# A change to a kernel

A Trainium2 kernel in raw Bass. Each change is traced through the code before it is run; then its result is given, and at the end why.

## The inputs

From the reference program:

~~~python
D_MODEL = 1024
BATCH = 1
SEQ = 512
DEPTH = 1
CHUNK = 64
N_META = 16
EPS = 1e-6
POOL_WIDTH = 512
POOL_GROUPS = 4
POOL_GROUP_DIM = POOL_WIDTH // POOL_GROUPS
POOL_WINDOWS = (2, 4, 8, 16)
GLA_HEADS = 4
GLA_DK = 64
GLA_DV = 128
GLA_KEY = GLA_HEADS * GLA_DK
GLA_VAL = GLA_HEADS * GLA_DV
GLA_GATE_RANK = 16
GLA_TAU = 16.0
D_FF = 4 * D_MODEL
IN_SIZES = (POOL_WIDTH, GLA_KEY, GLA_KEY, GLA_VAL, GLA_VAL, GLA_GATE_RANK, D_MODEL, D_MODEL)
N_IN = sum(IN_SIZES)
IN_SPLITS = [int(s) for s in np.cumsum(IN_SIZES)[:-1]]
MEM_LEN = 256
D_MIX = D_MODEL
D_RWKV = D_MIX // 2
D_CONV = D_MIX - D_RWKV
RWKV_HEAD = 64
RWKV_HEADS = D_RWKV // RWKV_HEAD
CONV_WIDTH = 31
DECAY_LORA = 64
AAA_LORA = 64
MV_LORA = 32
GATE_LORA = 128
XA_HEADS = 4
XA_HEAD_DIM = D_MODEL // XA_HEADS
D_FF_2 = -(-8 * D_MODEL // (3 * 256)) * 256
RMS_EPS = 1e-6
LN_EPS = 1e-5
GN_EPS = 64e-5
DECAY_SCALE = math.exp(-0.5)
N_RWKV_COLS = 3 * D_RWKV + DECAY_LORA + AAA_LORA + GATE_LORA
def setup_inputs(seed=0):
    out = dict(first_inputs(seed))
    for name, value in second_inputs(seed + 1).items():
        if name != "x":
            out[name + "_2"] = value
    return out
def setup_inputs(seed=0):
    import zlib
    import numpy as np
    out = dict(_drawn_inputs(seed))
    spreads = {}
    factors = {'b_gate': 3.307, 'gla_norm': 2.672, 'conv_ln_b_2': 4.667, 'k_k_2': 5.777, 'lnx_b_2': 5.768}
    for name, (base, spread) in spreads.items():
        noise = np.random.default_rng([zlib.crc32(name.encode()), seed]).standard_normal(out[name].shape)
        drawn = base * np.exp(spread * noise) if base else spread * noise
        out[name] = __import__('jax').numpy.asarray(drawn.astype(out[name].dtype))
    for name, factor in factors.items():
        out[name] = (out[name] * factor).astype(out[name].dtype)
    return out
~~~

## The kernel

This version passes the check below. Parts that the changes do not touch are left out, as marked.

~~~python
import concourse.bass as bass
from concourse import mybir
from contextlib import ExitStack
import math
P = 128
UNIT = 2048
DECAY = math.exp(-0.5)
CSH = 26
LAST = {1: 30, 2: 30, 3: 30 - CSH}
PFIRST = 3
TURNS_2 = """
aaaallaaasasxaxxXaXaaxXxXsxxxXnnnnXsXXlnsyyyyYnnYnyYnnnnnnYYnnnnsnnyyyYlYnlYnnnnnnsnnlnnsnnnnwtnltttwt
ttlltttwwtltttttwwttwwttttttttttlttttttltltttvttttlvvvllbbbbSbSzlzzzbZZbbbZZlbbbzzzNzNSlZNZZZNNNlSrr
rRRNrrrNRRRNNrrNNNRSNNNNNRRNNNNNSNNlNNNNllSNNSNNNNlN
# ... lines 15 to 24 stand in the diff
        ("conv_ln_g_2", 4), ("conv_ln_b_2", 4), ("w0_2", 4), ("a0_2", 4), ("k_k_2", 4), ("k_a_2", 4),
# ... lines 26 to 48 left out
def unit_list():
    u = []
    def t(tag, w, r0, nk, cols, width=128, kind="T"):
        u.append((tag, w, r0, nk, tuple(cols), width, kind))
    def pair(tag, w, c0, n, nk=8, r0=0):
        for i in range(n):
            t(tag, w, r0, nk, (c0 + 256 * i, c0 + 256 * i + 128))
    t("a", "w_in", 0, 8, (0, 128), 128, "K")
    t("a", "w_in", 0, 8, (256, 384))
    pair("k", "w_in", 768, 1)
# ... lines 59 to 65 stand in the diff
    pair("ga", "w_in", 2064, 4)
    pair("gb", "w_in", 3088, 4)
# ... lines 68 to 73 left out
    for i in range(7):
        t("p", "w_in_first_2", 0, 8, [1024 + 128 * P_ORDER[2 * i + j] for j in range(2)])
        if i == PFIRST - 1:
            for c in range(4):
# ... lines 78 to 83 stand in the diff
    pair("wq", "wq_2", 0, 4)
    pair("xo", "wo_2", 0, 4)
    for g in range(3):
# ... lines 87 to 89 left out
        pair("dn", "w_down_2", 0, 4, nt, 1024 * g)
    return u
# ... lines 92 to 98 stand in the diff
        self.new, self.sems, self.total, self.value = new, {}, {}, {}
    def up(self, sem, key, by=1):
        self.total[sem] = self.total.get(sem, 0) + by
        self.value[key] = (sem, self.total[sem])
        return self.handle(sem), by
# ... lines 104 to 115 left out
class Eng:
    def __init__(self, raw, letter, book, value):
        self.raw, self.letter, self.book, self.value, self.seen = raw, letter, book, value, {}
    def wait_ge(self, *keys):
        for key in keys:
            if key is None or self.value is None:
                continue
            sem, n = self.value[key]
            if n > self.seen.get(sem, 0):
                self.seen[sem] = n
                self.raw.wait_ge(self.book.handle(sem), n)
    def up(self, *key):
        stage = key[1] if key[0] == "mm" else key[0]
        return self.book.up(self.letter + "_" + stage.split(".")[0], key)
    def landed(self, sem, *key):
        return self.book.up("d_" + sem, key, 16)
    def mm(self, out_, l, x, start=True, stop=True):
# ... lines 133 to 135 left out
    def act(self, out_, in_, fn, scale=1.0, bias=0.0):
        return self.raw.activation(out_, in_, fn, bias=bias, scale=scale)
    def cp(self, out_, in_, scale=1.0):
        return self.raw.activation(out_, in_, mybir.ActivationFunctionType.Copy, scale=scale)
    def tt(self, out_, a, b, o):
        return self.raw.tensor_tensor(out_, a, b, o)
# ... lines 142 to 145 left out
    def stt(self, out_, a, s, b, o1, o2):
        return self.raw.scalar_tensor_tensor(out=out_, in0=a, scalar=s, in1=b, op0=o1, op1=o2)
    def dma(self, dst, src):
        return self.raw.dma_start(dst, src)
class Plan:
    def __init__(self):
        self.steps, self.bank, self.before = [], {}, {}
# ... lines 153 to 155 left out
        self.bgs, self.pace, self.rate, self.weight = [], {}, 1, {}
        self.unit, self.loaded, self.cut = 0, set(), set()
        self.turns, self.names, self.acts, self.seen = None, {}, 0, 0
        self.base = {}
        for n, u in enumerate(UNITS):
            self.base.setdefault(u[0], []).append(n)
    def put(self, *step):
        self.acts += 1
        self.steps.append(step)
    def take(self, pool, *key):
        b = self.pools[pool].pop(0)
        self.bank[key], self.before[key] = b, self.user.get(b)
        self.user[b] = key
    def rel(self, pool, *key):
        self.pools[pool].append(self.bank[key])
# ... lines 171 to 174 left out
    def mark(self, *key):
        self.acts += 1
        self.done.add(key)
    def has(self, *keys):
        return all(k in self.done for k in keys)
# ... lines 180 to 209 left out
    def drain(self, *gs):
        while any(g in self.bgs for g in gs) if gs else self.bgs:
            self.step(1)
    def begin(self, *gs):
        self.bgs += gs
    def load(self, n):
        if n < len(UNITS) and n not in self.loaded:
            self.loaded.add(n)
            self.put("load", n)
    def split(self, n):
        if n < len(UNITS) and n not in self.cut:
            self.cut.add(n)
            self.put("split", n)
    def next_unit(self, tag, ahead=True):
        n = self.unit
        self.unit += 1
        assert UNITS[n][0] == tag, (UNITS[n], tag)
        self.load(n)
        self.load(n + 1)
        self.split(n)
        if ahead:
            self.split(n + 1)
            self.load(n + 2)
        return n
    def tile(self, n, j, i, meta=False):
        tag = UNITS[n][0]
        what = "mw" if meta else "mm"
        if meta:
            self.take("D", "t." + tag + "_m", i)
        self.take("D", "t." + tag, i)
        self.put(what, n, j, i, 0)
        self.step(mid=True)
        self.put(what, n, j, i, 1)
        self.put("ev." + tag, i)
        if meta:
            self.rel("D", "t." + tag + "_m", i)
        self.rel("D", "t." + tag, i)
        self.step()
    def rows(self, n, i, name):
# ... lines 249 to 254 left out
    def pair(self, n, i0):
        tag = UNITS[n][0]
        for j in range(2):
            self.take("D", "t." + tag, i0 + j)
        for k in range(UNITS[n][3]):
            self.put("ko", n, i0, k)
# ... lines 261 to 266 left out
    def cols(self, name, pool="D"):
# ... lines 268 to 270 left out
    def spread(self, name, pool="D"):
        self.take(pool, name + ".s")
        self.put("spread", name)
        self.rel(pool, name + ".s")
def schedule():
    pl = Plan()
    put, mark, has = pl.put, pl.mark, pl.has
# ... lines 278 to 389 left out
        K = ("t.a" if h else "t.a_m", 2 + j)
# ... lines 391 to 412 left out
    bgp, bgm = bg_pool(), bg_mem()
    pl.begin(bgp, bgm)
    pl.pace[bgm] = 2
# ... lines 416 to 424 left out
        pl.tile(n, j, j, meta=True)
# ... lines 426 to 428 left out
    pl.drain(bgm)
    pl.two_bank_sets()
    pl.begin(bg_gla())
    for uu in range(2):
        n = pl.next_unit("v")
        pl.rows(n, 4, "m")
        for i in range(4):
# ... lines 436 to 459 stand in the diff
                pl.tile(n, j, 2 * uu + j)
        mark(tag)
    pl.drain()
    pl.one_bank_set()
    for uu in range(2):
# ... lines 465 to 473 left out
    for uu in range(1, 4):
        n = pl.next_unit("wo")
        for j in range(2):
            pl.tile(n, j, 2 * uu + j)
    put("gfg")
    def early():
# ... lines 480 to 492 stand in the diff
    ahead_ = early()
    for g in range(4):
        for uu in range(4):
            n = pl.next_unit("f1")
            i0 = 8 * g + 2 * uu
# ... lines 498 to 515 left out
        for uu in range(4):
# ... lines 517 to 560 left out
    def bg_conv():
# ... lines 562 to 580 left out
        for i in range(4):
            put("conv.sq", i)
# ... lines 583 to 589 stand in the diff
        for i in range(5):
            if i < 4:
                put("conv.scale", i)
# ... lines 593 to 732 left out
    def bg_mem2():
# ... lines 734 to 743 left out
        for uu in range(4):
# ... lines 745 to 748 left out
            for mt in range(2):
                pl.take("D", "t.vm", n, mt)
                for k in range(0, 8, 2):
                    put("rows", n, mt, "mem", k, k + 2)
                    if k == 6:
                        put("ev.vm", n, mt)
# ... lines 755 to 762 stand in the diff
            yield
        for uu in range(2):
            n = pl.next_unit("wa")
# ... lines 766 to 783 left out
    pl.follow(TURNS, c=bg_conv(), g=bg_conv_pool(), p=bg_prep(), h=bg_head(0), i=bg_head(1), f=bg_fin(), o=bg_out(), m=bg_mem2())
    due = 3
    for uu in range(2, 7):
# ... lines 787 to 819 left out
    def passes(tag, stat, tiles, nk, weave):
        i0 = 4 if tag != "dn" else 20
        for q in range(4):
            pl.take("D", "t." + tag, i0 + q)
        def part(q, h, k0=0, k1=nk):
            put("mh", *tiles[q], i0 + q, h, k0, k1)
# ... lines 826 to 842 left out
    def ahead(what, name, h, *ks):
# ... lines 844 to 854 left out
                    put("mh", *tiles[q], 4 + q, h, k, k + nk // (1 + h))
# ... lines 856 to 967 left out
    pl.follow(TURNS_2, a=bg_pass("wb", [(n, q) for q in range(4)], 4), s=bg_stat("o2.rs", "x3.rs"),
              x=bg_sum("o2", "o2.rs", 0), X=bg_operand("o2", 0), y=bg_sum("o2", "o2.rs", 1), Y=bg_operand("o2", 1),
              n=bg_next("wq", wq0), l=bg_weights(wq0, gu0 + 4), w=bg_tiles("wq", wq0 + 2, xo0, 4), t=bg_att(),
              v=bg_tiles("xo", xo0 + 1, xo0 + 2, 2), b=bg_pass("xo", [(xo0 + 2 + q // 2, q % 2) for q in range(4)], 8),
              S=bg_stat("xo.rs", "x4.rs"), z=bg_sum("xo", "xo.rs", 0), Z=bg_operand("xo", 0),
              r=bg_sum("xo", "xo.rs", 1), R=bg_operand("xo", 1), N=bg_next("gu", gu0))
    pl.turns_to_end()
    pl.unit = gu0 + 2
# ... lines 976 to 983 left out
        for uu in range(4 if g < 2 else 2):
# ... lines 985 to 998 left out
def program(nc, wstream, vecs, cf, cu, xT, metaT, memT, pmix, gup, wlr, wau, gupg, out, x2s, kvs):
    f32, f32r, u8 = mybir.dt.float32, mybir.dt.float32r, mybir.dt.uint8
    ALU, ACT = mybir.AluOpType, mybir.ActivationFunctionType
    MUL, ADD, SUB, MAX, MIN, POW = ALU.mult, ALU.add, ALU.subtract, ALU.max, ALU.min, ALU.pow
    pl = schedule()
    ctx = ExitStack()
    with ctx:
        def sb(name, shape, dt=f32):
            return ctx.enter_context(nc.sbuf_tensor(name, shape, dt))
        raw = [sb(f"raw{i}", [P, UNIT]) for i in range(2)]
        WH = [sb(f"wh{i}", [P, UNIT], f32r) for i in range(2)]
        WL = [sb(f"wl{i}", [P, UNIT], f32r) for i in range(2)]
# ... lines 1011 to 1021 stand in the diff
        cuts = [0, 8, 24, 34, 47, 55, 75]
# ... lines 1023 to 1046 left out
        def F(s, n=512):
            return ZF[:, place(s):place(s) + n]
        def R(s, n=512):
            return ZR[:, place(s):place(s) + n]
# ... lines 1051 to 1054 left out
        def vec(name, i=0):
            c = vcol(name) + i
            return V[:, c:c + 1]
# ... lines 1058 to 1077 left out
        def ps(*key):
            return banks[pl.bank[key]]
        def half(x, h):
            return x[:, 256 * h:256 * h + 256]
        def freed(*key):
            k = pl.before[key]
            if k and k[0] in ("fin.y1", "fin.yc"):
                return k[0:2]
            if k and k[0] in DIRECT:
                return DIRECT[k[0]]
            if k and k[0] == "xr.t":
                return ("xr.s", k[1][0:2], 7, 1)
            return k
# ... lines 1091 to 1093 left out
        RS528 = U[:, RS0:RS0 + 528]
# ... lines 1095 to 1101 stand in the diff
        xv = xT.rearrange("(k p) t -> p k t", p=P)
# ... lines 1103 to 1105 left out
        los = nc.dram_tensor("lo_scratch", (len(PIECES) * P, 1024), f32, kind="Internal").ap()
# ... lines 1107 to 1113 stand in the diff
        def a_ap(i):
# ... lines 1115 to 1126 left out
        Dm = [F(55), F(56)]
# ... lines 1128 to 1134 stand in the diff
        km_ap = [F(47 + i // 2)[:, (i % 2) * 256:(i % 2) * 256 + 256] for i in range(8)]
        vm_ap = [[F([51, 58, 59, 60][c])[:, mt * 256:mt * 256 + 256] for c in range(4)] for mt in range(2)]
        AC = [F(48 + i) for i in range(8)]
        def gate_parts(i, h):
            n0, n1 = ((16, 528), (0, 16))[h]
            if h:
                return n0, n1, sm[:, 32 * i:32 * i + 16], sm[:, 32 * i + 16:32 * i + 32]
# ... lines 1142 to 1150 stand in the diff
        def mem2_src(k):
# ... lines 1152 to 1154 left out
        def o_hl(i):
            return R(32 + i), R(40 + i if i < 7 else 63)
        def xr_hl(name, i):
# ... lines 1158 to 1164 stand in the diff
        def head_bufs(hp, hh):
# ... lines 1166 to 1178 left out
        sg, at, TC, TD, kkv, kp, Pp, nB = F(38), F(39), F(65), F(66), F(67), F(69), F(0), F(1)
# ... lines 1180 to 1228 left out
        def operand(tag, i, k, h=1):
            if tag in ("a", "k", "q", "v", "r", "ga", "gb"):
                xh, xl = xw(k)
                return xh[:, 16:528], xl[:, 16:528], ("in.x", k)
            if tag == "po":
                return R(34 + k), R(39 + k), ("in.mx", k)
            if tag == "go":
                return R(62 + k), R(29 + k), ("in.os", k)
            if tag == "wo":
                return R(8 + k), R(16 + k), ("in.m", k)
            if tag == "f1":
                return R(24 + k), R(32 + k), ("ffn.u", k)
            if tag == "f2":
                return R(40 + k), R(48 + k), ("ffn.h", i // 8 * 8 + k)
            if tag in ("cv", "p"):
                return R(8 + k), R(16 + k), ("mid.x", k)
            if tag == "wa":
# ... lines 1246 to 1254 stand in the diff
            if tag == "xo":
                return (*o_hl(k), ("att.o", k // 2, k % 2))
            if tag == "gu":
                return (*xr_hl("xo", k), ("xr.x", "xo", k, h))
            return R(32 + k), R(40 + k), ("swi.h", i // 8 * 8 + k)
# ... lines 1260 to 1268 left out
        def both(step):
            def pair(hp, *more):
                for hh in range(2):
                    step(hp, hh, *more)
# ... lines 1273 to 1277 left out
        def tensor(e):
            def dense(n, j, b, k, x, N, done=None, c0=0):
                _, _, _, nk, _, w, _ = UNITS[n]
                b = b[0:w, c0:c0 + N]
                c = (j * nk + k) * w
                lh, ll = WH[n % 2][:, c:c + w], WL[n % 2][:, c:c + w]
                xh, xl, key = x
                e.wait_ge(("w.hi", n, min(c // 1024, len(cut_list(n)) - 1)) if n in EARLY else None,
                          ("w.lo", n, min(c // 1024, len(cut_list(n)) - 1)), key)
                e.mm(b, lh, xh, start=(k == 0), stop=False)
                e.mm(b, lh, xl, start=False, stop=False)
                t = e.mm(b, ll, xh, start=False, stop=(k == nk - 1))
                if done and k == nk - 1:
                    t.then_inc(*e.up("mm", *done))
            def mm(n, j, i, half):
                tag, nk = UNITS[n][0], UNITS[n][3]
                K = ("t." + tag, i)
# ... lines 1295 to 1301 stand in the diff
                if k == 0 and h == 0:
                    e.wait_ge(freed(*K))
                if k == 0 and h == 1 and tag not in ("wq", "gu"):
# ... lines 1305 to 1307 left out
            def mh(n, j, i, h, k0, k1):
                for k in range(k0, k1):
                    part(n, j, i, k, h)
            def koh(n, i0, k, h):
# ... lines 1312 to 1319 left out
            def lr():
# ... lines 1321 to 1341 left out
            def mw(n, j, i, h):
                for k in range(8):
                    wide(n, j, i, k, h)
            def kw(n, i0, k):
# ... lines 1346 to 1361 left out
            def kt(n, j, i, k):
# ... lines 1363 to 1366 left out
            def ko(n, i0, k):
                tag = UNITS[n][0]
                for j in range(2):
# ... lines 1370 to 1376 stand in the diff
                K = ("t." + UNITS[n][0], n, i)
                b = ps(*K)
                if k0 == 0:
                    e.wait_ge(freed(*K))
                for k in range(k0, k1):
# ... lines 1382 to 1384 left out
                    e.wait_ge(("w.hi", n, k // 4) if n in EARLY else None, ("w.lo", n, k // 4), key)
# ... lines 1386 to 1390 left out
            def cols(s):
# ... lines 1392 to 1401 left out
            def spread(s):
                n = STAT[s][3]
                b, o = ps(s + ".s"), tn_of(s)
                e.wait_ge(freed(s + ".s"), (s + ".rt",))
                for i in range(nt_of(s)):
                    t = e.mm(b[:, i * 128:i * 128 + n], o[:, i:i + 1].to_broadcast([n, 128]), ident[0:n, 0:n])
                t.then_inc(*e.up("mm", s + ".s"))
            def idle(m):
                e.wait_ge(freed("idle"))
                for i in range(m):
                    e.mm(ps("idle")[:, 0:256], WH[0][:, 0:128], half(R(32), 0))
            def gla_gate(i, h):
# ... lines 1414 to 1484 left out
            def mix(g):
                e.wait_ge(freed("in.mx", g), ("in.pool", g), ("in.pm",))
                e.mm(ps("in.mx", g)[:, :], pmx[:, g * 128:(g + 1) * 128], F(43 + g)).then_inc(*e.up("mm", "in.mx", g))
# ... lines 1488 to 1496 left out
                e.mm(ps("prep.w", hp)[:, :], wau_sb[0:64, hs], F(36)[0:64, :]).then_inc(*e.up("mm", "prep.w", hp))
                e.wait_ge(freed("prep.a", hp))
                e.mm(ps("prep.a", hp)[:, :], wau_sb[64:128, hs], F(36)[64:128, :]).then_inc(*e.up("mm", "prep.a", hp))
# ... lines 1500 to 1516 left out
                halves(ps("prep.n", hp), TC, blk2).then_inc(*e.up("mm", "prep.n", hp))
            def prep_kn(hp):
                e.wait_ge(freed("prep.kn", hp), ("prep.pw", hp))
                per_head(ps("prep.kn", hp), tn[:, 36:44]).then_inc(*e.up("mm", "prep.kn", hp))
# ... lines 1521 to 1524 left out
                turn(ps("prep.vt", hp), F(VS[hp])).then_inc(*e.up("mm", "prep.vt", hp))
            def prep_turn(hp, c):
                e.wait_ge(freed("prep.t", hp, c), ("prep." + ("nB", "K", "P")[c], hp))
                turn(ps("prep.t", hp, c), (nB, F(KS[hp]), Pp)[c]).then_inc(*e.up("mm", "prep.t", hp, c))
# ... lines 1529 to 1658 left out
            def fin_y(hp):
# ... lines 1660 to 1669 left out
            def fin_var(hp):
                e.wait_ge(freed("fin.var", hp), ("fin.sq", hp))
                halves(ps("fin.var", hp), ND, blk2).then_inc(*e.up("mm", "fin.var", hp))
            def fin_rs(hp):
                e.wait_ge(freed("fin.rs", hp), ("fin.pw", hp))
                per_head(ps("fin.rs", hp), tn[:, 44:52]).then_inc(*e.up("mm", "fin.rs", hp))
            def fin_g(hp):
# ... lines 1677 to 1692 left out
            def att_out(g, d):
                b = ps("att.o", g, d)
                e.wait_ge(freed("att.o", g, d), ("att.t", g, 1), ("kv.v",))
                for mt in range(2):
                    t = e.mm(b[:, :], vm_ap[mt][g][:, d * 128:(d + 1) * 128], F(28 + 2 * (g % 2) + mt),
# ... lines 1698 to 1704 stand in the diff
                "prep.turn": prep_turn, "head.a": head_a, "head.pk": head_pk, "head.rt": head_rt, "head.qt": head_qt,
                "head.aa": head_aa, "head.tz": head_tz, "head.x": head_x, "head.z": head_z, "head.px": both(head_px),
                "head.gh": both(head_gh), "fin.y1": fin_y1, "fin.m": fin_m, "fin.n": fin_n, "fin.s": fin_s, "fin.yc": fin_yc, "fin.y": fin_y,
# ... lines 1708 to 1710 left out
        def scalar(e):
# ... lines 1712 to 1721 left out
            def split(n):
                for c, (a, b) in enumerate(cut_list(n)):
                    e.wait_ge(("w.in", n), used(n - 2))
                    e.cp(WH[n % 2][:, a:b], raw[n % 2][:, a:b]).then_inc(*e.up("w.hi", n, c))
# ... lines 1726 to 1740 left out
            def spread(s):
                acc, _, _, n, _, _, _, dst = STAT[s]
                if s + ".s" in DIRECT:
                    return
                e.wait_ge(("mm", s + ".s"), *BEFORE_SPREAD.get(s, []))
                e.cp(dst, ps(s + ".s")[:, 0:(nt_of(s) - 1) * 128 + n]).then_inc(*e.up(s + ".s"))
            def gla_gate(i, h):
# ... lines 1748 to 1790 left out
            def gla_out(i):
                for h in (2 * i, 2 * i + 1):
                    e.wait_ge(("mm", "gla.o", h), ("mm", "gla.kt", 1))
# ... lines 1794 to 1799 left out
            def mix(g):
                e.wait_ge(("mm", "in.mx", g), ("in.pool", 3))
# ... lines 1802 to 1809 stand in the diff
                e.act(F(39 + i), F(34 + i), ACT.Sigmoid).then_inc(*e.up("in.rsg", i))
            def ev_ga(i):
                T = (TMP, TMP2)[i % 2]
                e.wait_ge(("t.ga", i))
                e.act(T, T, ACT.Sigmoid).then_inc(*e.up("in.gs", i))
            def ev_gb(i):
                e.wait_ge(("t.gb", i))
                e.act(F(i), F(i), ACT.Sigmoid).then_inc(*e.up("in.gb", i))
            def og(h):
                e.wait_ge(("in.og", h), ("mm", "gla.o", 3))
                e.cp(R(62 + h), F(OS[h])).then_inc(*e.up("in.oh", h))
# ... lines 1821 to 1881 left out
            def prep_gates(hp):
# ... lines 1883 to 1885 left out
                e.act(at, ps("prep.a", hp)[:, :], ACT.Tanh, bias=hv[:, 4 + hp:5 + hp],
                      scale=0.5).then_inc(*e.up("prep.a", hp))
# ... lines 1888 to 1935 left out
            def fin_mu(hp):
                e.wait_ge(("mm", "fin.mu", hp))
                e.act(ND, ps("fin.mu", hp)[:, :], ACT.Square).then_inc(*e.up("fin.sq", hp))
                e.cp(M2, ps("fin.mu", hp)[:, :]).then_inc(*e.up("fin.mu", hp))
            def fin_g(hp):
                e.wait_ge(("fin.g", hp))
# ... lines 1942 to 1948 stand in the diff
            def ev_wb(i):
                e.wait_ge(("t.wb", i))
                for h in range(2):
                    squares(f"o2.rs{h}", i, half(YS[i], h))
            def evh_wb(i, h):
                e.wait_ge(("t.wb" if h else "t.wb.0", i))
# ... lines 1955 to 1961 stand in the diff
                                                 (("t.p", 13),), (("p.w", 12),), (("p.w", 13),)][k // 2])
                e.cp(mem2_hl(k)[0], mem2_src(k), scale=vec("mem_norm_g_2", k)).then_inc(*e.up("mem.h2", k))
            def xr_a(name, k, h):
                tag, _, new, _, g = XR[name]
                e.wait_ge(("xr.s", name, k, h), ("mm", tag + ".0", 7))
                e.cp(half(xr_hl(name, k)[0], h), half(F(k), h),
                     scale=vec("norm_gains_2", g + k)).then_inc(*e.up("xr.h", name, k, h))
                squares(f"{new}{h}", k, half(F(k), h))
            def att_score(h, tt):
                c = 16 * (h % 2) + 4 * tt
                e.wait_ge(("att.mx", h, tt), ("mm", "t.wb", 7))
# ... lines 1973 to 2025 left out
        def vector(e):
            def lo(key, dst, src, hi, *of):
                e.wait_ge(of)
                e.tt(dst, src, rb(hi), SUB).then_inc(*e.up(*key))
            def lo_scaled(key, dst, src, s, hi, *of):
                e.wait_ge(of)
                e.stt(dst, src, s, rb(hi), MUL, SUB).then_inc(*e.up(*key))
# ... lines 2033 to 2035 left out
            def split(n):
                if n in EARLY:
                    return
                for c, (a, b) in enumerate(cut_list(n)):
                    lo(("w.lo", n, c), WL[n % 2][:, a:b], raw[n % 2][:, a:b], WH[n % 2][:, a:b], "w.hi", n, c)
# ... lines 2041 to 2069 left out
            def cols(s):
# ... lines 2071 to 2089 left out
            def ev_v(n, i):
                uu = n - pl.base["v"][0]
# ... lines 2092 to 2111 left out
            def gla_gate(i, h):
# ... lines 2113 to 2171 left out
            def mix(g):
# ... lines 2173 to 2238 left out
            def x2(i):
                e.wait_ge(("mid.a.s",), ("mid.a.sq", i), ("mid.b.sq", i), ("mid.xh", i), ("mid.x", i))
                e.stt(F(i), F(i), vec("norm_final", i), RA, MUL, MUL).then_inc(*e.up("mid.x2", i))
            def tap_v(i, tap):
# ... lines 2243 to 2251 left out
                else:
                    e.wait_ge(("conv.v", i, tap - 1), ("mm", "t.p", 13) if i > 1 else None)
                    e.stt(CO[i], src, w_, acc, MUL, ADD).then_inc(*e.up("conv.acc", i))
            def conv_join():
                e.wait_ge(("conv.acc", 3), ("conv.g", 3, 30))
                e.tt(CO[3], CO[3], CP, ADD).then_inc(*e.up("conv.j"))
            def conv_mean():
                e.wait_ge(("mm", "conv.mean"))
                for i in range(3):
                    e.tt(CO[i], CO[i], ps("conv.mean")[:, :], SUB).then_inc(*e.up("conv.mt", i))
                e.tt(CO[3], CO[3], ps("conv.mean")[:, :], SUB).then_inc(*e.up("conv.mean"))
            def conv_scale(i):
# ... lines 2264 to 2271 stand in the diff
                e.ts(hv[:, 4:8], V[:, a0:a0 + 4], 0.5, MUL)
# ... lines 2273 to 2279 left out
            def p_mix(i):
                f, x = P_ORDER[i], F(PSLOT[P_ORDER[i]])
                e.wait_ge(("p.s", i))
                e.stt(x[:, 1:512], ZB[i % 2][:, 0:511], vec("mu_first_2", f), x[:, 1:512], MUL, ADD).then_inc(*e.up("p.w", i))
# ... lines 2284 to 2378 left out
            def fin_y(hp):
# ... lines 2380 to 2382 left out
            def fin_var(hp):
                e.wait_ge(("mm", "fin.var", hp))
                e.ts(tn[:, 44:52], ps("fin.var", hp)[:, 0:8], 1.0 / 64, MUL, s2=64e-5, o2=ADD).then_inc(*e.up("fin.var", hp))
            def fin_rs(hp):
                e.wait_ge(("mm", "fin.rs", hp), ("fin.mu", hp))
                e.stt(M2, M2, vec("lnx_g_2", hp), ps("fin.rs", hp)[:, :], MUL, MUL).then_inc(*e.up("fin.rs", hp))
            def fin_g(hp):
                e.wait_ge(("fin.rs", hp), ("prep.bo", hp))
                e.stt(M2, M2, vec("lnx_b_2", hp), F(VS[hp]), ADD, ADD).then_inc(*e.up("fin.t5", hp))
                e.wait_ge(("mm", "fin.g", hp), ("fin.t5", hp))
                e.tt(M2, M2, ps("fin.g", hp)[:, :], MUL).then_inc(*e.up("fin.g", hp))
                lo(("fin.out", hp), R(VS[hp]), M2, R(RO[hp]), "fin.oh", hp)
            def cat(i):
                lo(("cat", i), cat_hl(i)[1], F(47 + i), cat_hl(i)[0], "cat.h", i)
            def ev_wb(i):
                e.wait_ge(("mm", "t.wb", i), ("t.wa", i), ("fin.out", 3))
                e.tt(YS[i], ps("t.wb", i)[:, :], WP[i], ADD).then_inc(*e.up("t.wb", i))
            def evh_wb(i, h):
# ... lines 2401 to 2418 stand in the diff
                e.ts(vm_out[mt], ps("t.vm", n, mt)[:, 0:256], tn_of("mem.rs")[:, mt:mt + 1],
                     MUL).then_inc(*e.up("t.vm", n, mt))
            def xr_a(name, k, h):
# ... lines 2422 to 2425 left out
                e.wait_ge(("mm", f"{stat}{h}.s"), (f"{stat}{h}.sq", k), (tag if h or k < 4 else tag + ".0", k))
                e.stt(z, y, vec("norm_gains_2", g + k), sp, MUL, MUL).then_inc(*e.up("xr.a", name, k, h))
# ... lines 2428 to 2469 left out
            def end_b(_, i, h):
                if i % 2 == 0:
                    e.wait_ge(("end.a", i, h), ("xr.s", "xo", i, 1), ("xr.h", "xo", i, 1), ("x4.rs1.sq", i))
                    e.tt(half(F(i), h), half(F(i), h), half(AC[i], h), ADD).then_inc(*e.up("end.b", i, h))
            run(e, {
# ... lines 2475 to 2480 left out
                "conv.mean": conv_mean, "conv.scale": conv_scale, "conv.out": conv_out, "pset": pset, "ev.p": ev_p,
                "p.mix": p_mix, "prep.gates": prep_gates, "prep.scan": prep_scan,
# ... lines 2483 to 2489 stand in the diff
            })
        def gpsimd(e):
            def add_squares(s, n):
                if n and not (n == 7 and s in LATE):
                    acc, tmps = STAT[s][0], STAT[s][1]
                    e.wait_ge((s + ".sq", n), (s + ".acc", n - 1) if n > 1 else (s + ".sq", 0))
# ... lines 2496 to 2499 left out
            def cols(s):
# ... lines 2501 to 2544 left out
            def fin_var(hp):
                power(tn[:, 44:52], ("fin.pw", hp), "fin.var", hp)
            def ev_wb(i):
                for h in range(2):
                    add_squares(f"o2.rs{h}", i)
            def evh_wb(i, h):
                add_squares(f"o2.rs{h}", i)
            def mem_x(k):
                add_squares("mem.rs", k)
# ... lines 2554 to 2588 left out
        def sync(e):
            def load(n):
                sz = unit_size(UNITS[n])
                o = sum(unit_size(u) for u in UNITS[:n]) * P
                if n >= 2:
                    e.wait_ge(("w.hi" if n - 2 in EARLY else "w.lo", n - 2, len(cut_list(n - 2)) - 1),
                              ("mm", "t.v", n - 2, 4) if UNITS[n - 2][0] == "v" else None)
                e.dma(raw[n % 2][:, 0:sz],
                      wstream[o:o + P * sz].rearrange("(p n) -> p n", n=sz)).then_inc(*e.landed(f"w{n % 2}", "w.in", n))
# ... lines 2598 to 2606 left out
            def split(n):
                if n not in EARLY:
                    return
                for c, (a, b) in enumerate(cut_list(n)):
                    p = PIECES.index((n, c))
                    e.wait_ge(used(n - 2), ("early.out", p))
                    e.dma(rb(WL[n % 2][:, a:b]), los[p * P:p * P + P, :]).then_inc(*e.landed(f"wl{n % 2}{c}", "w.lo", n, c))
# ... lines 2614 to 2641 left out
            def x2(i):
# ... lines 2643 to 2648 left out
            def x2r():
                e.wait_ge(("mid.x2o", 7), ("fin.out", 3), ("mm", "fin.y", 3))
                for i in range(8):
                    e.dma(F(i), x2v[:, i, :]).then_inc(*e.landed(f"x{i}", "o2.xd", i))
            def mem_in():
                e.wait_ge(("in.x", 7), ("in.rs.sq", 7), ("mm", "t.lr", 0))
                e.dma(mraw.rearrange("p (k t) -> p k t", t=256),
                      memT.rearrange("(k p) t -> p k t", p=P)).then_inc(*e.landed("mem", "mem.in"))
            def mem_in2():
                for j, f in enumerate((56, 57, 47, 48)):
                    if j < 2:
                        e.wait_ge(("mid.hc", 2 + j))
                    else:
# ... lines 2662 to 2679 stand in the diff
                    e.dma(F([51, 58, 59, 60][c]), kvs[(4 + c) * P:(5 + c) * P, :]).then_inc(*e.landed("kvv", "kv.v"))
            def end_b(_, i, h):
                e.wait_ge(("end.b", i, h))
                e.dma(half(ov[:, i, :], h), half(F(i), h)).then_inc(*e.landed("out", "end.out", i, h))
# ... lines 2684 to 2713 left out
    for tag, w, r0, nk, cols, width, kind in unit_list():
# ... lines 2715 to 2734 left out
    M, H = {}, {"le": s % 64 <= t, "lt": s % 64 < t, "eq": s % 64 == t}
# ... lines 2736 to 2780 left out
~~~

## The check

Each version is built for the chip and then run in the instruction-level simulator with its race detector on. The run must end, and the outputs must be finite and agree with the reference within bounds. A version can fail by a data race, a semaphore race, a deadlock, NaN or inf, wrong values, a read of memory that it has not written, or a refusal by the build. The simulator fills memory that was never written with NaN and refuses most reads of bytes that still belong to an earlier tile.

## Change 1, to the kernel above

~~~diff
--- before.py
+++ after.py
@@ -15,10 +15,10 @@
 """
 TURNS = """
 ...pp.p..p....pg.pgg.pgg.gpg.pppc.g.ppccc.ccg.gpcgpg.hhcccgcghgcghc.ghgg.chccchcgggg..hccchgg.h.cpch
-gcgp.gpghpchcc.c.ch.gccg.hcpg.cpgmcphc..cpph.ppgcghpcp.hg.hpcphgiicmchmmmffgpmmpcmiiccpmmiiggpmiciii
-fcccpfgmgmfpmmfcmmfpgcfpimcfippfimmcimmpcpfgcpmcpcfhifiihpmfimchhmpighhigchmgmpcggifhcgicchcgphfmmmm
-gmfgpcfgffcmmgfcmhcgpfhgmgppfhcfpmpcmcpmchcpfhcfpfhhpfihificfmiiicichhiicihichcffffffficifiicfoioooi
-foifofofoiifofoofoofifoioffffoofffoofoffofofofoofoooffoooooooo
+gcgp.gpghpchcc.c.ch.gccg.hcpg.cpgmcphc..cpph.ppgcghpcp.hg.hpcphmgiicmchmmmffgpmmpcmiicmcpmmiigmgpmic
+imiifmcccmpfgmgmfpmmfcmmfpgcmfpimcfipmpfimmcimmpcpfmgcpmcpcmfhimfiimhpmfimchhmpigmhhmigchmgmpcgmgimf
+hcgmiccmhcmgphfmmmmgmfgpmcfmgffcmmgfcmhcgpmfhgmgppfmhcfpmpcmcpmchcmpfhmcfpmfhmhpfmihmifimcfmiiicmich
+hmiicimhichmcfffmffffmicifmiicfoioooifoifofofoiifofoofoofifoioffffoofffoofoffofofofoofoooffoooooooo
 """
 VECS = [("norm_mix", 8), ("pool_scale", 4), ("b_gate", 2), ("gla_norm", 4), ("norm_ffn", 8), ("norm_final", 8),
         ("mem_norm_g_2", 8), ("norm_gains_2", 48), ("mu_first_2", 14), ("conv_w_2", 124), ("conv_b_2", 4),
@@ -59,7 +59,6 @@
     pair("q", "w_in", 512, 1)
     for i in range(2):
         t("v", "w_in", 0, 8, (1024 + 256 * i,), 256, "M")
-    pair("km", "wkv_2", 0, 4)
     for i in range(2):
         t("po", "w_pool_out", 0, 4, [512 * i + 128 * j for j in range(4)])
     pair("r", "w_in", 1536, 2)
@@ -78,6 +77,7 @@
                 t("cv", "w_in_first_2", 0, 8, (128 * c, 512 + 128 * c))
     for i in range(4):
         t("vm", "wkv_2", 0, 8, (1024 + 256 * i,), 256, "M")
+    pair("km", "wkv_2", 0, 4)
     for half, tag in enumerate(("wa", "wb")):
         for i in range(2):
             t(tag, "w_out_2", 512 * half, 4, [512 * i + 128 * j for j in range(4)])
@@ -92,7 +92,7 @@
 def unit_size(u):
     return u[3] * len(u[4]) * u[5]
 UNITS = unit_list()
-EARLY = [n for n, u in enumerate(UNITS) if u[0] in ('cv', 'vm', 'wa', 'wb', 'wq') or u[0] == "p" and UNITS[n - 2][0] in ("p", "cv")]
+EARLY = [n for n, u in enumerate(UNITS) if u[0] in ('cv', 'vm', 'km', 'wa', 'wb', 'wq') or u[0] == "p" and UNITS[n - 4][0] in ("p", "cv")]
 PIECES = [(n, c) for n in EARLY for c in range(2)]
 class Book:
     def __init__(self, new):
@@ -436,24 +436,17 @@
             pl.rows(n, i, "x")
             if uu == 0 and i == 1:
                 pl.cols("mem.rs")
-            if uu == 0 and i == 2:
-                pl.spread("mem.rs")
+            if uu == 1:
+                pl.drain(bgp)
+                pl.take("D", "in.mx", i)
+                put("mix", i)
+                pl.rel("D", "in.mx", i)
         mark("v", uu)
-    pl.drain(bgp)
-    for uu in range(4):
-        n = pl.next_unit("km")
-        for j in range(2):
-            if j == 0:
-                pl.take("D", "in.mx", uu)
-                put("mix", uu)
-                pl.rel("D", "in.mx", uu)
-            pl.tile(n, j, 2 * uu + j)
     for uu in range(2):
         n = pl.next_unit("po")
         for j in range(4):
             pl.tile(n, j, 4 * uu + j)
-    pl.rate = 2
-    for tag, cnt in (("r", 2), ("ga", 4), ("gb", 4)):
+    for tag, cnt, pl.rate in (("r", 2, 3), ("ga", 4, 3), ("gb", 4, 2)):
         for uu in range(cnt):
             n = pl.next_unit(tag)
             for j in range(2):
@@ -480,13 +473,13 @@
         t = 0
         while True:
             for p in range(len(PIECES)):
-                if int(1.15 * p) == t - 4:
+                if p == t - 4:
                     put("early.out", p)
             for p in range(len(PIECES)):
-                if int(1.15 * p) == t:
+                if p == t:
                     put("early.in", p)
             for p in range(len(PIECES)):
-                if int(1.15 * p) == t - 3:
+                if p == t - 3:
                     put("early", p)
             t += 1
             yield
@@ -583,7 +576,7 @@
             yield
         pl.cols("conv.n", "M")
         yield
-        while not has(("vm", 3, 1)):
+        while not has(("vm", 3, 1), ("prep", 3)):
             yield
         pl.spread("conv.n", "M")
         yield
@@ -755,8 +748,25 @@
                         pl.rel("D", "t.vm", n, mt)
                         mark("vm", uu, mt)
                     yield
+        pl.spread("mem.rs", "M")
+        yield
+        for uu in range(4):
+            n = pl.next_unit("km", ahead=False)
+            pl.split(n + 1)
+            pl.load(n + 2)
+            yield
+            for j in range(2):
+                i = 2 * uu + j
+                pl.take("D", "t.km", i)
+                for k in range(0, 8, 2):
+                    put("mk", n, j, i, k, k + 2)
+                    if k == 6:
+                        put("ev.km", i)
+                        pl.rel("D", "t.km", i)
+                        mark("km", uu, j)
+                    yield
     def bg_out():
-        while not has(("conv",), ("vm", 3, 1)):
+        while not has(("conv",), ("km", 3, 1)):
             yield
         for i in range(4):
             put("cat", i)
@@ -1011,11 +1021,10 @@
         V = sb("vecs_sb", [P, NV + 34])
         C = sb("cf_sb", [P, NCF])
         U = sb("cu_sb", [P, NCU], u8)
-        mh = sb("mh", [P, 8, 16])
+        MR = sb("mr", [P, 256])[:, :]
+        mh, sm, km16 = MR[:, 0:128].rearrange("p (k t) -> p k t", t=16), MR[:, 128:192], MR[:, 192:256]
         msq = sb("msq", [P, 16])
         mrs = sb("mrs", [P, 16])
-        sm = sb("sm", [P, 64])
-        km16 = sb("km16", [P, 64])
         x_raw_m = mh
         tn = sb("tn", [P, 64])
         dsm3 = sb("dsm3", [P, 24])
@@ -1095,7 +1104,7 @@
         RS512 = U[:, RS0 + 528:NCU]
         lrs, vmeta, gup_sb, khm, wlr_sb = F(70, 528), F(33), F(72)[:, 0:256], F(72)[:, 256:512], F(71)[:, 256:512]
         ACC, TMP, RSTD, TMP2 = F(66), F(67), F(68), F(69)
-        RA, MR = F(63), F(38)[:, 256:512]
+        RA = F(63)
         cu_raw, pmx = F(55, NCU), F(54)
         gfg, hv, omu, hka = V[:, NV:NV + 8], V[:, NV + 8:NV + 16], V[:, NV + 16:NV + 30], V[:, NV + 30:NV + 34]
         rc4 = tn[:, 0:4]
@@ -1107,7 +1116,7 @@
         def early_slot(p):
             return 8 + 4 * (p % 4)
         mraw = F(0, 2048)
-        kv_out = [F(73), F(74), F(50)]
+        km_out = [F(40)[:, 0:256], F(40)[:, 256:512]]
         vm_out = [F(51)[:, 256:512], F(40)[:, 0:256]]
         ident = mat("ident")
         blk2 = c64(mat("blk"))[:, :, 0:1]
@@ -1128,7 +1137,7 @@
         WP = [F(i) for i in (51, 45, 46, 56, 57, 58, 42, 43)]
         SC = [F(62 + z) for z in range(4)]
         ZC = [F(47, 2168)[:, 542 * i:542 * (i + 1)] for i in range(4)]
-        CS = [64, 44, 22, 23]
+        CS, CR = [64, 44, 22, 23], [38, 39, 49, 50]
         CO, CP = [F(i) for i in CS], F(58)
         ZB = [F(42), F(43)]
         wau_sb, gupg_sb = F(40), F(41)
@@ -1142,9 +1151,6 @@
             return n0, n1, F([57, 62][i]), F([58, 63][i])
         def mem_src(k):
             return mraw[:, k * 256:(k + 1) * 256]
-        def mem_hl(k):
-            ks = slice((k % 2) * 256, (k % 2) * 256 + 256)
-            return R(4 + k // 2)[:, ks], R(k // 2)[:, ks]
         def mem2_hl(k):
             ks = slice((k % 2) * 256, (k % 2) * 256 + 256)
             return R([28, 68, 42, 43][k // 2])[:, ks], R([56, 57, 47, 48][k // 2])[:, ks]
@@ -1158,7 +1164,7 @@
             return R(16 + i), R([52, 53, 54, 55, 56, 57, 61, 62][i] if name == "o2" else 24 + i)
         XR = {"o2": ("t.wb", "o2.rs", "x3.rs", 8, 16), "xo": ("t.xo", "xo.rs", "x4.rs", 24, 32)}
         def cat_hl(i):
-            return R(CS[i]), R(47 + i)
+            return R(CS[i]), R(CR[i])
         def prep_bufs(hp):
             z = hp % 3
             return (*[F(i) for i in [(3, 5, 7, 2), (4, 6, 52, 59), (21, 72, 73, 74)][z]], dsm3[:, 8 * z:8 * z + 8])
@@ -1246,9 +1252,7 @@
                 return (*cat_hl(k), ("cat", k))
             if tag == "wb":
                 return R(RO[k]), R(VS[k]), ("fin.out", k)
-            if tag == "km":
-                return (*mem_hl(k), ("mem.x", k))
-            if tag == "vm":
+            if tag in ("vm", "km"):
                 return (*mem2_hl(k), ("mem.x2", k))
             if tag == "wq":
                 return (*xr_hl("o2", k), ("xr.x", "o2", k, h))
@@ -1295,7 +1299,13 @@
                 if half == 0:
                     e.wait_ge(freed(*K))
                 for k in range(nk // 2) if half == 0 else range(nk // 2, nk):
-                    dense(n, j, ps(*K), k, operand(tag, i, k), 256 if tag == "km" else 512, K)
+                    dense(n, j, ps(*K), k, operand(tag, i, k), 512, K)
+            def mk(n, j, i, k0, k1):
+                K = ("t.km", i)
+                if k0 == 0:
+                    e.wait_ge(freed(*K))
+                for k in range(k0, k1):
+                    dense(n, j, ps(*K), k, operand("km", i, k), 256, K)
             def part(n, j, i, k, h):
                 tag = UNITS[n][0]
                 K = ("t." + tag, i)
@@ -1370,7 +1380,7 @@
                     K = ("t." + tag, i0 + j)
                     if k == 0:
                         e.wait_ge(freed(*K))
-                    dense(n, j, ps(*K), k, operand(tag, i0 + j, k), 256 if tag == "km" else 512, K)
+                    dense(n, j, ps(*K), k, operand(tag, i0 + j, k), 512, K)
             def rows(n, i, name, k0=0, k1=8):
                 if name == "m":
                     return meta_rows(n, i)
@@ -1698,7 +1708,7 @@
                              start=(mt == 0), stop=(mt == 1))
                 t.then_inc(*e.up("mm", "att.o", g, d))
             run(e, {
-                "mm": mm, "idle": idle, "lr": lr, "mw": mw, "kw": kw, "kt": kt, "ko": ko, "mh": mh, "koh": koh, "rows": rows, "cols": cols, "spread": spread, "gla.gate": gla_gate,
+                "mm": mm, "idle": idle, "lr": lr, "mw": mw, "kw": kw, "kt": kt, "ko": ko, "mh": mh, "koh": koh, "mk": mk, "rows": rows, "cols": cols, "spread": spread, "gla.gate": gla_gate,
                 "gla.score": gla_score, "gla.turn": gla_turn, "gla.turnm": gla_turnm, "gla.state0": gla_state0,
                 "gla.state": gla_state, "gla.out": gla_out, "mix": mix, "conv.mean": conv_mean,
                 "prep.gates": prep_gates, "prep.norm": prep_norm, "prep.kn": prep_kn, "prep.vmm": prep_vmm,
@@ -1802,8 +1812,6 @@
                 e.cp(R(34 + g), ps("in.mx", g)[:, :], scale=vec("pool_scale", g)).then_inc(*e.up("in.mxh", g))
             def ev_po(i):
                 e.wait_ge(("mm", "t.po", i))
-                if i == 7:
-                    e.wait_ge(("kv.out", 1), ("kv.out", 2), ("kv.out", 3))
                 e.cp(F(43 + i), ps("t.po", i)[:, :]).then_inc(*e.up("t.po", i))
             def ev_r(i):
                 e.wait_ge(("t.r", i))
@@ -1942,7 +1950,7 @@
                 e.cp(R(RO[hp]), M2).then_inc(*e.up("fin.oh", hp))
             def cat(i):
                 e.wait_ge(("conv.res", i))
-                e.cp(cat_hl(i)[0], F(47 + i)).then_inc(*e.up("cat.h", i))
+                e.cp(cat_hl(i)[0], F(CR[i])).then_inc(*e.up("cat.h", i))
             def ev_wa(i):
                 e.wait_ge(("mm", "t.wa", i), ("conv.res", 3), ("p.w", 13))
                 e.cp(WP[i], ps("t.wa", i)[:, :]).then_inc(*e.up("t.wa", i))
@@ -1955,7 +1963,6 @@
                 squares(f"o2.rs{h}", i, half(YS[i], h))
             def mem_x(k):
                 e.wait_ge(("mem.in",))
-                e.cp(mem_hl(k)[0], mem_src(k), scale=vec("mem_norm_g_2", k)).then_inc(*e.up("mem.h", k))
                 squares("mem.rs", k, mem_src(k))
             def mem_x2(k):
                 e.wait_ge(("mem.in2", k // 2), *[(("mm", "head.rt", 0, 0), ("mm", "head.rt", 0, 1)),
@@ -2264,8 +2271,8 @@
                 e.wait_ge(("conv.n.s",), ("conv.n.sq", i), ("conv.mean",))
                 e.stt(CO[i], CO[i], vec("conv_ln_g_2", i), F(51), MUL, MUL).then_inc(*e.up("conv.x", i))
             def conv_out(i):
-                e.wait_ge(("conv.sg", i), ("conv.x", i), ("mm", "t.vm", pl.base["vm"][3], 1))
-                e.stt(F(47 + i), CO[i], vec("conv_ln_b_2", i), F(45 + i % 2), ADD, MUL).then_inc(*e.up("conv.res", i))
+                e.wait_ge(("conv.sg", i), ("conv.x", i))
+                e.stt(F(CR[i]), CO[i], vec("conv_ln_b_2", i), F(45 + i % 2), ADD, MUL).then_inc(*e.up("conv.res", i))
             def pset():
                 w0, a0, mu, ka = vcol("w0_2"), vcol("a0_2"), vcol("mu_first_2"), vcol("k_a_2")
                 e.ts(hv[:, 0:4], V[:, w0:w0 + 4], 0.5, MUL)
@@ -2401,18 +2408,11 @@
                 K = ("t.wb" if h else "t.wb.0", i)
                 e.wait_ge(("mm", *K), ("t.wa", i), ("fin.out", 3))
                 e.tt(half(YS[i], h), half(ps("t.wb", i), h), half(WP[i], h), ADD).then_inc(*e.up(*K))
-            def mem_x(k):
-                e.wait_ge(("mem.rs.sq", k))
-                lo_scaled(("mem.x", k), mem_hl(k)[1], mem_src(k), vec("mem_norm_g_2", k), mem_hl(k)[0], "mem.h", k)
             def mem_x2(k):
                 lo_scaled(("mem.x2", k), mem2_hl(k)[1], mem2_src(k), vec("mem_norm_g_2", k), mem2_hl(k)[0], "mem.h2", k)
-            def kv_tile(t):
-                if t >= 6:
-                    e.wait_ge(("kv.out", t // 2 - 3))
-                return half(kv_out[t // 2 % 3], t % 2)
             def ev_km(i):
-                e.wait_ge(("mm", "t.km", i), ("mem.rs.s",))
-                e.tt(kv_tile(i), ps("t.km", i)[:, 0:256], MR, MUL).then_inc(*e.up("t.km", i))
+                e.wait_ge(("mm", "t.km", i), ("mem.rs.s",), ("kv.out", i // 2 - 1, i % 2) if i >= 2 else ("kv.out", 7, 1) if i == 0 else None)
+                e.tt(km_out[i % 2], ps("t.km", i)[:, 0:256], MR, MUL).then_inc(*e.up("t.km", i))
             def ev_vm(n, mt):
                 uu = n - pl.base["vm"][0]
                 e.wait_ge(("mm", "t.vm", n, mt), ("mem.rs.rt",), ("kv.out", 3 + uu, mt) if uu else None)
@@ -2483,7 +2483,7 @@
                 "prep.decay": prep_decay, "prep.norm": prep_norm, "prep.kn": prep_kn, "prep.rk": prep_rk, "prep.v": prep_v, "prep.scale": prep_scale, "prep.shift": prep_shift,
                 "head.a": both(head_a), "head.pk": both(head_pk), "head.rt": both(head_rt),
                 "head.qt": both(head_qt), "head.x": both(head_x), "head.z": both(head_z), "fin.y1": fin_y1, "fin.m": both(fin_m), "fin.n": both(fin_n), "fin.s0": fin_s0, "fin.s": fin_s,
-                "fin.y": fin_y, "fin.var": fin_var, "fin.rs": fin_rs, "fin.g": fin_g, "cat": cat, "ev.wb": ev_wb, "evh.wb": evh_wb, "mem.x": mem_x, "mem.x2": mem_x2,
+                "fin.y": fin_y, "fin.var": fin_var, "fin.rs": fin_rs, "fin.g": fin_g, "cat": cat, "ev.wb": ev_wb, "evh.wb": evh_wb, "mem.x2": mem_x2,
                 "ev.km": ev_km, "ev.vm": ev_vm, "ev.wq": ev_wq,
                 "att.score": att_score, "att.out": att_out, "xr.a": xr_a, "xr.b": xr_b, "ev.gu": ev_gu, "ev.dn": ev_dn,
                 "evh.dn": evh_dn, "end.a": end_a, "end.b": end_b,
@@ -2662,18 +2662,16 @@
                         e.wait_ge(("conv.m", 0, 30), ("conv.acc", 1))
                     e.dma(F(f).rearrange("p (k t) -> p k t", t=256),
                           memT[256 * j:256 * j + 256, :].rearrange("(k p) t -> p k t", p=P)).then_inc(*e.landed(f"me{j}", "mem.in2", j))
-            def kv_store(p, *last):
-                e.wait_ge(last)
-                e.dma(kvs[p * P:p * P + P, :], kv_out[p % 3]).then_inc(*e.landed(f"kvo{p % 3}", "kv.out", p))
             def ev_km(i):
-                if i % 2:
-                    kv_store(i // 2, "t.km", i)
+                p, j = i // 2, i % 2
+                e.wait_ge(("t.km", i))
+                e.dma(kvs[p * P:p * P + P, 256 * j:256 * j + 256], km_out[j]).then_inc(*e.landed(f"kvm{j}", "kv.out", p, j))
             def ev_vm(n, mt):
                 p = 4 + n - pl.base["vm"][0]
                 e.wait_ge(("t.vm", n, mt))
                 e.dma(kvs[p * P:p * P + P, 256 * mt:256 * mt + 256], vm_out[mt]).then_inc(*e.landed(f"kvv{mt}", "kv.out", p, mt))
             def kvr():
-                e.wait_ge(("kv.out", 1), ("kv.out", 2), ("kv.out", 3), ("kv.out", 7, 0), ("kv.out", 7, 1), ("mm", "t.wa", 7), ("t.wb", 7))
+                e.wait_ge(("kv.out", 3, 0), ("kv.out", 3, 1), ("kv.out", 7, 0), ("kv.out", 7, 1), ("mm", "t.wa", 7), ("t.wb", 7))
                 e.dma(F(47, 2048).rearrange("p (s n) -> p s n", n=512),
                       kvs[0:512, :].rearrange("(s p) n -> p s n", p=P)).then_inc(*e.landed("kvk", "kv.k"))
                 for c in range(4):
~~~

### Trace

1. Hunks in order.
- TURNS: more `m` turns.
- unit_list: the `km` pair moves from after `v` to after `vm`. EARLY gains `km`, and the `p` test looks four units back.
- schedule: `spread("mem.rs")` leaves phase 1; `mix` moves into the second `v` unit; rates 3, 3, 2; early pieces come one per turn.
- bg_conv also holds for `("prep", 3)`. bg_mem2 gains `spread("mem.rs", "M")` and the km tiles. bg_out holds for `("km", 3, 1)`.
- `MR` is a new tensor [P,256], with `mh`, `sm`, `km16` as views of it. `km_out` is the two halves of F(40). `CR = [38, 39, 49, 50]`; `mem_hl` is removed.
- `cat_hl` low half is R(CR[i]); km operands come from `mem2_hl`; new `mk`.
- Waits removed from `ev_po` and `conv_out`. Vector `mem_x` and the `mem.h` copy are removed.
- `ev_km` is rewritten on vector and sync, with semaphores `kvm0`, `kvm1`; `kvr` uses the new keys.

2. Scalar `cat` and vector `cat`: do they read the same source? `conv_out` now writes `F(CR[i])`, slots 38, 39, 49, 50. Scalar `cat` copies `F(CR[i])` into R(CS[i]), which matches. Vector `cat` stands outside the diff and is unchanged:
`lo(("cat", i), cat_hl(i)[1], F(47 + i), cat_hl(i)[0], "cat.h", i)`.
- i=0: destination R(38), source F(47), but the result is in F(38).
- i=1: destination R(39), source F(48), but the result is in F(39).
- i=2: F(49) = CR[2]. i=3: F(50) = CR[3]. Both are right.

Tiles 0 and 1 take their low half from a slot that no longer holds the conv result.

3. What F(47) and F(48) hold at that read. `mem_in2` loads `(56, 57, 47, 48)` with raw `memT`. Then `mem_x2` writes `mem2_hl(k)[1]`, which is `R([56, 57, 47, 48][k // 2])`: k=4,5 go to slot 47 and k=6,7 to slot 48, both halves. The slots therefore hold lo_mem = src·g − hi, the float32r rounding residue of the scaled memory. It is written and finite, so the simulator's NaN fill is not met.

The read goes through the F view of bytes last written through R. The passing `lo` reads its `hi` through `rb(hi)`, and F(47) and R(47) are columns `place(47)` of ZF and ZR. How those two are declared is left out.

4. The value that follows. For k=0,1 `wa` gets xh = hi and xl = lo_mem − hi. `dense` issues three matmuls: `lh·xh`, `lh·xl`, `ll·xh`.
- The sum is lh·hi + lh·(lo_mem − hi) + ll·hi = lh·lo_mem + ll·hi.
- Both terms are residues, against the wanted (lh+ll)·x.

`wa` has nk=4, so two of the four contraction tiles drop out: 256 of the 512 conv channels vanish from the output projection. WP, YS and everything after them carry a finite error of the size of that contribution, on every schedule.

5. Is the misread of F(47/48) ordered? The writer `mem_x2` runs on the same vector queue and much earlier. Vector `ev_km(7)` waits on `("mm","t.km",7)`, whose matmuls waited on each `("mem.x2", k)`. bg_out puts `cat` only after `("km",3,1)`, so the chain orders write before read. The next printed writer is `kvr`, which waits `("mm","t.wa",7)`; that follows the `("cat", k)` waits. The misread adds no race.

6. `conv_out` loses `("mm","t.vm",…,1)`. That wait guarded slots 47 and 48, which are vm operands and are no longer written here. The new targets 38 and 39 are `sg, at = F(38), F(39)` of prep.
- The schedule holds the conv tail for `("prep", 3)`, so vector `conv_out` is queued after vector's prep steps.
- `at` is written by scalar `prep_gates`. `conv_out` waits `("conv.sg", i)`, a later scalar increment.
- The readers of `sg` and `at` are left out, so write-after-read order against another engine cannot be shown.

This is a possible race and is not established.

7. `km_out` in F(40). `km_out[0]` is the same bytes as `vm_out[1]`, and i=0 waits `("kv.out",7,1)`, the last store from it.
- i=2 waits (0,0), i=3 waits (0,1), i=7 waits (2,1): each is the previous store from the same half.
- i=1 has no wait and writes F(40)[:,256:512], part of `wau_sb`, which the tensor engine reads in `prep_gates` through `wau_sb[64:128, hs]`.
- `ev_km(1)` waits `("mm","t.km",1)`. The Trainium skill, TensorE page, states that matmuls start and end in program order, so this closes if `prep.gates(3)` is put before `mk` of tile 1. That position depends on TURNS against yields that are left out.

8. Semaphores `kvm0` and `kvm1`. Each takes four DMAs, reaching 16, 32, 48, 64. Store i+2 waits `("t.km", i+2)`, which waited for store i to land, so one DMA is in flight per semaphore. That is what the Trainium skill's DMA page asks for. `kvr` waits (3,0) and (3,1), each at 64, which covers all eight stores. Rows p·128 to p·128+127 of `kvs`, columns 0–511, are all written. The keys (7,1) and (3,j) do not collide, since km uses p=0..3 and vm uses p=4..7.

9. `MR` and its views. Columns 0:128, 128:192 and 192:256 add up to 256. The old tensors took 512+256+256 = 1024 bytes and the new one takes 1024, so space is unchanged. Scalar `spread` writes (nt−1)·128+n columns, the same width as the old 256-column MR. It now runs in the second layer, long after the meta uses in phase 1. `ev_km` waits `("mem.rs.s",)` before it reads MR. The tensor `spread` reads `tn_of("mem.rs")`, which `ev_vm` also reads late, so those columns survive. The name `mh` is rebound as a function only inside `tensor`, as before.

10. EARLY. Four vm, four km, two wa, two wb and four wq units give 16, plus four cv. The p test with PFIRST=3 runs over the order p0 p1 p2 cv×4 p3..p6.
- Old test, n−2: p2 and p3..p6 qualify, 5 units; the old total is 12+4+5 = 21 units, 42 pieces.
- New test, n−4: p3..p6 qualify, 4 units; the total is 16+4+4 = 24 units, 48 pieces.

The last old `early.out` fell at t = int(1.15·41)+4 = 51 and the last new one at 47+4 = 51, so the span of the generator is the same. All km units have size 2048 and two pieces.

11. Removed blocks. `ev_po`'s wait guarded `kv_out` slot 50 = F(43+7), and no early kv store remains. `mem.h` and `mem.x` have no printed waiter left. `mk` waits `freed` at k0=0 and increments `("mm","t.km",i)` at k=7. `pl.drain(bgp)` precedes each `mix`. Whether the `m` turns and the higher rates fit the generators depends on `follow` and `step`, which are left out.

12. Weighing. The stale `F(47 + i)` in vector `cat` is certain on every schedule, ordered, and finite (steps 2–5). The accesses in steps 6 and 7 would be met earlier in the run, but they are only possible and the schedule gates point toward order. The build has no printed ground to refuse. The run is expected to end with outputs that differ from the reference beyond bounds.

Verdict before the run: it gives wrong values (chance of passing: 3 in 100).

### Result

The version read memory that it had not written, or went out of bounds.

~~~text
RuntimeError: Attempt to read data for sbuf tensor zf47 (id: 28) accessed memory that's potentially conflicting with
  - zr47 (line 1043, 
~~~

## Trying a fix

Step 2 found the fault: the vector `cat` still reads `F(47 + i)`. The message's `zf47` is F(47), the source for tile 0, and `zr47` is R(47), which `mem_x2` wrote last; the simulator refuses that read, where step 3 expected finite residues. The message is cut after `line 1043`.

~~~diff
--- before.py
+++ after.py
@@ -2401,5 +2401,5 @@
                 lo(("fin.out", hp), R(VS[hp]), M2, R(RO[hp]), "fin.oh", hp)
             def cat(i):
-                lo(("cat", i), cat_hl(i)[1], F(47 + i), cat_hl(i)[0], "cat.h", i)
+                lo(("cat", i), cat_hl(i)[1], F(CR[i]), cat_hl(i)[0], "cat.h", i)
             def ev_wb(i):
                 e.wait_ge(("mm", "t.wb", i), ("t.wa", i), ("fin.out", 3))
~~~

With `F(CR[i])` the vector `cat` subtracts the copy from the conv result it was made from, in slots 38, 39, 49 and 50, and writes the residue in place, as the old code did in 47 to 50. No space or semaphore is added. Still open are the orders of steps 6 and 7: slots 38 and 39 against prep, and `km_out[1]` against `wau_sb`. The schedule gates point toward order, so a pass is likelier than not. Chance of passing: 77 in 100.

The patched version passed the check.

The run confirms that vector `cat` was the refused reader and shows that the accesses of steps 6 and 7, which the patch leaves as they were, did not stop this run; their order rests on left-out lines, and the patched version was not run on a chip. The patch cures the fault and gives up no part of the change. "`zf47` is F(47)" is too narrow: `cuts = [0, 8, 24, 34, 47, 55, 75]` suggests one tensor for slots 47 to 54, and the same for `zr47`, a likely reading as the declarations are left out. The part of the message that is shown therefore does not tell tile 0 from tile 1.

## Why change 1 failed

The deciding rule comes from the check and the message: most reads are refused while their bytes still belong to another tensor, even when they hold finite data.

Before the change, `conv_out` wrote `F(47 + i)` ahead of the read, behind the wait on `("mm", "t.vm", pl.base["vm"][3], 1)`, so the reader's name owned the bytes.

A chip would be harmed too (from the code): two of the four `wa` operand tiles nearly drop out.

The trace in hindsight. Step 2 found the faulty line, and step 3 stopped at a point that is true but not enough: "It is written and finite, so the simulator's NaN fill is not met." It tested only the NaN rule, noted "the F view of bytes last written through R" and dropped the point, as if written bytes could be read under either name.

The check's text refuses most reads of bytes that still belong to an earlier tile. The printed code points the same way: `F` and `R` index separate `ZF` and `ZR`, and `lo` reads its `hi` through `rb(hi)`.

Step 12's "The run is expected to end" is therefore false, and so is the verdict of wrong values, since the read stops the run before the outputs are compared. The counts in steps 8–10 hold on recount (64; 1024 bytes; 42 and 48 pieces; t=51).

To carry over. When a result moves to new slots, update every reader, including those outside the diff. For a stale read, check under which name (`F` or `R`) the old slot was last written, because on most reads a different name stops the simulator before any wrong value is compared.
